# A change to a kernel

A Trainium2 kernel in raw Bass for eight cores. Each change is traced through the code before it is run; then its result is given, and at the end why.

## The inputs

From the reference program:

~~~python
D_MODEL = 1024
BATCH = 16
SEQ = 4096
DEPTH = 1
POOL_GROUPS = 4
POOL_WINDOWS = (2, 4, 8, 16)
POOL_WIDTH = D_MODEL // 2
POOL_GROUP_DIM = POOL_WIDTH // POOL_GROUPS
N_HEADS = 8
QK_NOPE_DIM = 128
QK_ROPE_DIM = 64
V_DIM = 128
Q_LORA = D_MODEL // 4
KV_LORA = D_MODEL // 8
QK_DIM = QK_NOPE_DIM + QK_ROPE_DIM
ROPE_THETA = 10000.0
Q_BLOCK = 128
D_FF = 4 * D_MODEL
EPS = 1e-6
IN_COLS = POOL_WIDTH + Q_LORA + KV_LORA + QK_ROPE_DIM + 2 * D_MODEL
SPLITS = tuple(np.cumsum([POOL_WIDTH, Q_LORA, KV_LORA, QK_ROPE_DIM, D_MODEL]).tolist())
def setup_inputs(seed: int = 0) -> dict:
    key = jax.random.key(seed)
    ks = jax.random.split(key, 24)
    L, D = DEPTH, D_MODEL
    def w(k, shape, fan_in):
        return jax.random.normal(k, shape, jnp.float32) * fan_in ** -0.5
    def gain(k, shape):
        return 1.0 + 0.01 * jax.random.normal(k, shape, jnp.float32)
    x = jax.random.normal(ks[0], (BATCH, SEQ, D), jnp.float32)
    offsets = jax.random.randint(ks[1], (BATCH, 1), 0, 1024, jnp.int32)
    positions = (jnp.arange(SEQ, dtype=jnp.int32)[None, :] + offsets).astype(jnp.int32)
    return {
        "x": x,
        "positions": positions,
        "g_mix": gain(ks[2], (L, D)),
        "w_in": w(ks[3], (L, D, IN_COLS), D),
        "b_gate": 0.01 * jax.random.normal(ks[4], (L, 2 * D), jnp.float32),
        "pool_w": w(ks[5], (L, POOL_GROUPS, POOL_GROUP_DIM, POOL_GROUP_DIM), POOL_GROUP_DIM),
        "pool_scale": gain(ks[6], (L, POOL_WIDTH)),
        "w_pool_proj": w(ks[7], (L, POOL_WIDTH, D), POOL_WIDTH),
        "g_q": gain(ks[8], (L, Q_LORA)),
        "w_uq": w(ks[9], (L, Q_LORA, N_HEADS * QK_DIM), Q_LORA),
        "g_kv": gain(ks[10], (L, KV_LORA)),
        "w_ukv": w(ks[11], (L, KV_LORA, N_HEADS * (QK_NOPE_DIM + V_DIM)), KV_LORA),
        "w_attn_proj": w(ks[12], (L, N_HEADS * V_DIM, D), N_HEADS * V_DIM),
        "w_out": w(ks[13], (L, D, D), D),
        "g_mlp": gain(ks[14], (L, D)),
        "w_mlp_in": w(ks[15], (L, D, D_FF), D),
        "w_mlp_out": w(ks[16], (L, D_FF, D), D_FF),
        "g_final": gain(ks[17], (D,)),
    }
~~~

## The kernel

This version passes the check below. Parts that the changes do not touch are left out, as marked.

~~~python
import math
import numpy as np
import concourse.bass as bass
import concourse.mybir as mybir
from concourse.bass_utils import run_bass_kernel_spmd
F32 = mybir.dt.float32
BF16 = mybir.dt.bfloat16
I32 = mybir.dt.int32
U8 = mybir.dt.uint8
ALU = mybir.AluOpType
AF = mybir.ActivationFunctionType
D = 1024
T = 512
NH = 8
NP = NH // 2
EPS = 1e-6
SCALE = 1.0 / math.sqrt(192.0)
NSLOT = 5
N_CORES = 8
C_GMIX, C_GMLP, C_GFIN, C_PSC, C_GQ, C_GKV, C_BG, C_INVF, C_SGN, C_EPS, NCOL = 0, 8, 16, 24, 28, 30, 31, 47, 48, 49, 50
HOST_PIECES = ([("z", i) for i in range(5)] + [("g", i) for i in range(8)] + [("wqr", 0)]
               + [("wo", i) for i in range(4)] + [("w1", i) for i in range(16)] + [("w2", i) for i in range(16)])
MADE_PIECES = [("wqa", 0)] + [("wpp", i) for i in range(2)] + [("wvo", i) for i in range(4)]
WSC = {p: i for i, p in enumerate(HOST_PIECES + MADE_PIECES)}
ZSETS = [[4, 5], [6, 7], [8], [0, 1], [2, 3]]
ZORDER = [4, 5, 6, 7, 8, 0, 1, 2, 3]
def lhs_piece(W, colsets):
    K = W.shape[0]
    kc = K // 128
    out = np.zeros((128, 2048), np.float32)
    blocks = [W[:, cs].reshape(kc, 128, 128).transpose(1, 0, 2) for cs in colsets]
    arr = np.stack(blocks, axis=1).reshape(128, -1)
    out[:, : arr.shape[1]] = arr
    return out
def host_prep(inp):
# ... lines 36 to 97 left out
    invcnt = np.tile((1.0 / np.arange(1, 17, dtype=np.float32))[None, :], (128, 1)).astype(np.float32)
    return dict(wst=wst, A1=A1, A2=A2, A3=A3, A4=A4, poolwt=poolwt, wpp=wpp, cols=cols, ident=ident, tri=tri,
                invcnt=invcnt)
def build(nseq=2, nch=8):
    S_LEN = nch * T
    NTOK = nseq * S_LEN
    NCHUNK = nseq * nch
    nc = bass.Bass("TRN2", target_bir_lowering=False)
    x_d = nc.dram_tensor("x", [NCHUNK, 128, 8 * T], F32, kind="ExternalInput").ap()
    pos_d = nc.dram_tensor("pos", [1, NTOK], I32, kind="ExternalInput").ap()
    wst_d = nc.dram_tensor("wst", [len(HOST_PIECES), 128, 2048], F32, kind="ExternalInput").ap()
    A1_d = nc.dram_tensor("A1", [128, 2048], F32, kind="ExternalInput").ap()
    A2_d = nc.dram_tensor("A2", [128, 1024], F32, kind="ExternalInput").ap()
    A3_d = nc.dram_tensor("A3", [128, 1024], F32, kind="ExternalInput").ap()
    A4_d = nc.dram_tensor("A4", [128, 8192], F32, kind="ExternalInput").ap()
    poolwt_d = nc.dram_tensor("poolwt", [128, 512], F32, kind="ExternalInput").ap()
    wpp_d = nc.dram_tensor("wpp", [128, 4096], F32, kind="ExternalInput").ap()
    cols_d = nc.dram_tensor("cols", [128, NCOL], F32, kind="ExternalInput").ap()
    ident_d = nc.dram_tensor("ident", [128, 128], F32, kind="ExternalInput").ap()
    tri_d = nc.dram_tensor("tri", [128, 128], F32, kind="ExternalInput").ap()
    invcnt_d = nc.dram_tensor("invcnt", [128, 16], F32, kind="ExternalInput").ap()
    out_d = nc.dram_tensor("out", [NCHUNK, 128, 8 * T], F32, kind="ExternalOutput").ap()
    wsc_d = nc.dram_tensor("wsc", [len(WSC), 128, 2048], BF16).ap()
    ctxs = []
    def sb(name, shape, dt):
        cm = nc.sbuf_tensor(name, shape, dt)
        ctxs.append(cm)
        return cm.__enter__()
    def ps(name, shape, dt):
        cm = nc.psum_tensor(name, shape, dt)
        ctxs.append(cm)
        return cm.__enter__()
    def sem(name):
        cm = nc.semaphore("s_" + name)
        ctxs.append(cm)
        return cm.__enter__()
    ring = sb("ring", [128, NSLOT * 2048], BF16)
    X = [sb("X%d" % i, [128, 8, T], F32) for i in range(2)]
# ... lines 136 to 164 left out
    banks = [psS[:, i, :] for i in range(4)] + [psO[:, i, :] for i in range(2)] + [psJ[:, i, :] for i in range(2)]
    def V(t, off, nbytes, dt):
        return t[:, off:off + nbytes].bitcast(dt)
    fT = V(fTu, 0, 32768, BF16).rearrange("p (g t) -> p g t", g=32)
    uT = V(fTu, 0, 8448, F32).rearrange("p (g t) -> p g t", g=4)
# ... lines 170 to 177 left out
    PT = [V(PTu, 2048 * i, 2048, BF16).rearrange("p (e t) -> p e t", e=2) for i in range(4)]
    NPT = 4
# ... lines 180 to 191 left out
    poolwts = V(rbufu, 4096, 1024, BF16).rearrange("p (g c) -> p g c", g=4)
    A1s = hT2[:, 0:4, :].rearrange("p a (b r) -> p (a b) r", r=256)
    A2s = hT2[:, 4:6, :].rearrange("p a (b c) -> p (a b) c", c=128)
    A3s = hT2[:, 6:8, :].rearrange("p a (b c) -> p (a b) c", c=128)
    wppf = gts[:].rearrange("p a t -> p (a t)").bitcast(F32).rearrange("p (g n) -> p g n", g=4)
    wppb = X[1][:, 0:4, :].rearrange("p a t -> p (a t)").bitcast(BF16).rearrange("p (g n) -> p g n", g=4)
    wpps = X[1][:, 4:8, :].rearrange("p a t -> p (a t)").bitcast(BF16).rearrange("p (q j g m) -> p q j g m", q=2, j=4, g=4)
    zdst = [uT[:, g, 16:528] for g in range(4)] + [cq[:, 0, :], cq[:, 1, :], ckv, kr, krs]
    def col(i):
        return cols[:, i:i + 1]
    class Eng:
        def __init__(self, e):
            self.e, self.met, self.held = e, {}, None
        def wait_ge(self, sem, val):
            if val <= self.met.get(sem.name, 0):
                return
            self.met[sem.name] = val
            if self.held:
                self.e.wait_ge(*self.held)
            self.held = (sem, val)
        def flush(self):
            if self.held:
                self.e.wait_ge(*self.held)
            self.held = None
            return self.e
        def go(self, ins):
            held, self.held = self.held, None
            if held:
                ins._wait_ge(*held)
            return ins
    pe, dve, act, pool, sp = Eng(nc.tensor), Eng(nc.vector), Eng(nc.scalar), Eng(nc.gpsimd), Eng(nc.sync)
    xsem, osem, psem = sem("x"), sem("out"), sem("pos")
    rsem = [sem("ring%d" % s) for s in range(NSLOT)]
    GROUP = {"z": 1, "g": 2, "wqr": 1, "wo": 4, "w1": 4, "w2": 4, "wqa": 1, "wpp": 2, "wvo": 4}
    gsem = {(k, i): sem("w_%s%d" % (k, i)) for k, i in HOST_PIECES + MADE_PIECES if i % GROUP[k] == 0}
    csem = {(k, i): gsem[(k, i - i % GROUP[k])] for k, i in HOST_PIECES + MADE_PIECES}
    s_cols, s_inv, s_ident, s_tri, s_poolw, s_wppf = [sem(n) for n in
        ("cols", "invcnt", "ident", "tri", "poolwt", "wpp_in")]
    s_A1, s_A2, s_A3, s_A4 = sem("A1"), sem("A2"), sem("A3"), [sem("A4_%d" % i) for i in range(4)]
    s_const, s_bgh = sem("const"), sem("bgh")
    s_wqam, s_wqae, s_wvm, s_wvD, s_wvA = [sem(n) for n in ("wqa_mm", "wqa_ev", "wvo_mm", "wvo_evD", "wvo_evA")]
    s_wpsc, s_wpm, s_wpe = sem("wpp_scaled"), sem("wpp_mm"), sem("wpp_ev")
    zmm, zA, zD = sem("z_mm"), sem("z_evA"), sem("z_evD")
    sqs, ssqmm, lnq, rst = sem("lat_sq"), sem("lat_mm"), sem("lat_ln"), sem("lat_rstd")
    gmm, gev = sem("gate_mm"), sem("gate_ev")
    posd, s_posi, phas, phsub, trig = sem("posf"), sem("posi"), sem("phase"), sem("phase_sub"), sem("trig")
    cqns, ckvns, ktr, ckvt = sem("cqn"), sem("ckvn"), sem("ktr_mm"), sem("ckvtok")
    kts, kt2s, krd = sem("kt1"), sem("kt2"), sem("kr")
    qamm, qaA, qaD = sem("qabs_mm"), sem("qabs_evA"), sem("qabs_evD")
    qrmm, rts, qrs = sem("qr_mm"), sem("rt"), sem("qr")
    halos, padd, pst, pxt, hcp, dadd, dxt, dhc = [sem(n) for n in
        ("halo_in", "pool_addP", "pooled", "pool_edgeP", "halo_outP", "pool_addD", "pool_edgeD", "halo_outD")]
    smm, exps, pvmm, esad, finmm, fln, frc, ocA, ocD, ots = [sem(n) for n in
        ("s_mm", "exp", "pv_mm", "esum", "fin_mm", "fin_ln", "fin_rec", "o_evA", "o_evD", "oT")]
    gpl, gvo, gtt, yts = sem("gp_mm"), sem("gv_mm"), sem("gate_mul"), sem("yT")
    womm, woad = sem("wo_mm"), sem("x_add")
    n1sq, n1mm, n1ln, n1rs, n1h = [sem("n1_" + n) for n in ("sq", "mm", "ln", "rstd", "h")]
    n2sq, n2mm, n2ln, n2rs, n2h = [sem("n2_" + n) for n in ("sq", "mm", "ln", "rstd", "h")]
    nfsq, nfmm, nfln, nfrs, nfo = [sem("nf_" + n) for n in ("sq", "mm", "ln", "rstd", "out")]
    m1mm, rel, fsD, fsP = sem("m1_mm"), sem("relu"), sem("fT_D"), sem("fT_P")
    m2mm, m2ad = sem("m2_mm"), sem("x_add2")
    NKB = [4 * (ci % nch) + 4 for ci in range(NCHUNK)]
    NU = [NP * n for n in NKB]
    U0 = [sum(NU[:ci]) for ci in range(NCHUNK + 1)]
    TAIL = (8, 24)
    def mlp_upto(ci, u):
        return (512 - sum(TAIL)) * (u + 1) // NU[ci] if 1 <= ci < NCHUNK else 0
    def mlp1_done(m):
        return min(m, 256) // 8
    def mlp2_done(m):
        return max(m - 256, 0) // 32
    def slot_items(ci):
        out = []
        for u in range(NU[ci]):
            p, kb = divmod(u, NKB[ci])
            out.append(("s", u))
            if p >= 1 and kb == min(2, NKB[ci] - 1):
                out.append(("f", p - 1))
            if u == NU[ci] // 4 and ci + 1 < NCHUNK:
                out.append(("n", 0))
        out.append(("f", NP - 1))
        return out
    ITEMS = [slot_items(ci) for ci in range(NCHUNK)]
    SLOT = [{it: k % 2 for k, it in enumerate(ITEMS[ci])} for ci in range(NCHUNK)]
    P1JOBS = ([("z", n) for n in range(5)] + [("n2", 0)] + [("z", n) for n in range(5, 9)] + [("ss", 0), ("ss", 1)]
              + [("g", n) for n in range(8)] + [("kt", 0)] + [("qa", h) for h in range(8)]
              + [("g", n) for n in range(8, 12)] + [("qr", n) for n in range(8)] + [("g", n) for n in range(12, 16)])
    P1BANK = {j: k % 8 for k, j in enumerate(P1JOBS)}
    PIECES = []
    for ci in range(NCHUNK + 1):
        if ci < NCHUNK:
            PIECES += [(ci, "z", i) for i in range(5)] + [(ci, "g", i) for i in range(4)] + [(ci, "wqa", 0)]
            PIECES += [(ci, "g", 4), (ci, "g", 5), (ci, "wqr", 0), (ci, "g", 6), (ci, "g", 7)]
        if ci >= 1:
            PIECES += [(ci, "w1", i) for i in range(16)] + [(ci, "w2", i) for i in range(16)]
        if ci < NCHUNK:
            PIECES += [(ci, "wpp", 0), (ci, "wvo", 0), (ci, "wvo", 1), (ci, "wpp", 1), (ci, "wvo", 2), (ci, "wvo", 3)]
            PIECES += [(ci, "wo", i) for i in range(4)]
    PAT = {p: g for g, p in enumerate(PIECES)}
    def z_out(n, ci):
        return (zD, 5 * ci + n // 2 + 1) if n % 2 == 0 else (zA, 4 * ci + n // 2 + 1)
    def qabs_out(h, ci):
        return (qaA, 4 * ci + h // 2 + 1) if h % 2 == 0 else (qaD, 4 * ci + h // 2 + 1)
    def ft_out(fc, ci):
        return (fsP, 10 * ci + fc // 3 + 1) if fc % 3 == 2 else (fsD, 22 * ci + fc + 1 - (fc + 1) // 3)
    def piece_free(g):
        ci, kind, i = PIECES[g]
        if kind == "z":
            return zmm, 9 * ci + [2, 4, 5, 7, 9][i]
        if kind == "g":
            return gmm, 16 * ci + 2 * i + 2
        if kind == "wqa":
            return qamm, 8 * ci + 8
        if kind == "wqr":
            return qrmm, 8 * ci + 8
        if kind == "w1":
            return m1mm, 32 * (ci - 1) + 2 * i + 2
        if kind == "w2":
            return m2mm, 16 * (ci - 1) + i + 1
        if kind == "wpp":
            return gpl, 8 * ci + 4 * i + 4
        if kind == "wvo":
            return gvo, 8 * ci + 2 * i + 2
        return womm, 8 * ci + 2 * i + 2
    def load_x_norm(ci):
        if ci >= 3:
            sp.wait_ge(osem, 16 * (ci - 2))
        if ci == 1:
            sp.wait_ge(n1h, 8)
        sp.flush().dma_start(out=X[max(ci - 1, 0) % 2][:].rearrange("p a t -> p (a t)"), in_=x_d[ci]).then_inc(xsem, 16)
    def load_x_residual(ci):
        if ci + 1 < NCHUNK:
            sp.wait_ge(n1h, 8 * (ci + 2))
        else:
            sp.wait_ge(osem, 16 * (ci - 1))
        sp.flush().dma_start(out=X[ci % 2][:].rearrange("p a t -> p (a t)"), in_=x_d[ci]).then_inc(xsem, 16)
    def x_norm_in(ci):
        return xsem, 16 * (2 * ci if ci else 1)
    def x_residual_in(ci):
        return xsem, 16 * (2 * ci + 3 if ci + 1 < NCHUNK else 2 * NCHUNK)
    def load_pos(ci):
        if ci >= 1:
            sp.wait_ge(yts, 8 * ci)
        sp.flush().dma_start(out=posi, in_=pos_d[0:1, ci * T:(ci + 1) * T].partition_broadcast(128)).then_inc(psem, 16)
    def store(ci):
        sp.wait_ge(nfo, 8 * ci + 8)
        sp.flush().dma_start(out=out_d[ci], in_=X[ci % 2][:].rearrange("p a t -> p (a t)")).then_inc(osem, 16)
    def load_piece(g):
        s = g % NSLOT
        if g >= NSLOT:
            sp.wait_ge(*piece_free(g - NSLOT))
        sp.wait_ge(csem[PIECES[g][1:]], 16 * GROUP[PIECES[g][1]])
        sp.flush().dma_start(out=ring[:, s * 2048:(s + 1) * 2048], in_=wsc_d[WSC[PIECES[g][1:]]]).then_inc(rsem[s], 16)
    def sp_program():
        load_x_norm(0)
# ... lines 347 to 361 left out
        for g, (ci, kind, i) in enumerate(PIECES):
            load_piece(g)
            if (kind, i) == ("z", 4) and ci + 1 < NCHUNK:
                load_x_norm(ci + 1)
            if (ci == 0 and (kind, i) == ("wpp", 0)) or (1 <= ci < NCHUNK and (kind, i) == ("w2", 8)):
                load_x_residual(ci)
            if (kind, i) == ("wo", 3):
# ... lines 369 to 375 left out
    def take(b, gives):
        if b in freed_by:
            pe.wait_ge(*freed_by[b])
        freed_by[b] = gives
    def piece(ci, kind, i):
        g = PAT[(ci, kind, i)]
        s = g % NSLOT
        pe.wait_ge(rsem[s], 16 * (g // NSLOT + 1))
        return ring[:, s * 2048:(s + 1) * 2048]
    def chain(b, lhs, rhs, done):
        n = len(lhs)
        for k in range(n):
            ins = pe.go(nc.tensor.matmul(out=banks[b], lhsT=lhs[k], rhs=rhs[k], start=(k == 0), stop=(k == n - 1)))
        ins.then_inc(done, 1)
    def pe_z(ci, n):
        zp = [0, 0, 1, 1, 2, 3, 3, 4, 4][n]
        j = ZSETS[zp].index(ZORDER[n])
        b = P1BANK[("z", n)]
        take(b, z_out(n, ci))
        rv = piece(ci, "z", zp).rearrange("p (j k m) -> p j k m", j=2, k=8)
        pe.wait_ge(n1h, 8 * ci + 8)
        chain(b, [rv[:, j, kc, :] for kc in range(8)], [hT1[:, kc, :] for kc in range(8)], zmm)
    def pe_gate(ci, n):
        b = P1BANK[("g", n)]
        take(b, (gev, 16 * ci + n + 1))
        gv = piece(ci, "g", n // 2).rearrange("p (j k m) -> p j k m", j=2, k=8)
        chain(b, [gv[:, n % 2, kc, :] for kc in range(8)], [hT1[:, kc, :] for kc in range(8)], gmm)
    def pe_n1_sum(ci, b):
        pe.wait_ge(s_const, 1)
        pe.wait_ge(n1sq, 4 * ci + 4)
        chain(b, [onesb[:]] * 8, [sqA[:, kc, :] for kc in range(8)], n1mm)
    def pe_n2_sum(ci):
        b = P1BANK[("n2", 0)]
        take(b, (n2ln, ci + 1))
        pe.wait_ge(n2sq, 4 * ci + 4)
        chain(b, [onesb[:]] * 8, [sqB[:, kc, :] for kc in range(8)], n2mm)
    def pe_nf_sum(ci, b):
        take(b, (nfln, ci + 1))
        pe.wait_ge(nfsq, 4 * ci + 4)
        chain(b, [onesb[:]] * 8, [sqA[:, kc, :] for kc in range(8)], nfmm)
    def pe_latent_sums(ci):
        for i, sl in enumerate(((0, 1), (2,))):
            b = P1BANK[("ss", i)]
            take(b, (lnq, 2 * ci + i + 1))
            pe.wait_ge(sqs, 2 * ci + i + 1)
            chain(b, [onesb[:] for _ in sl], [sq[:, k, :] for k in sl], ssqmm)
    def pe_ktrans(ci):
        c = ci % nch
        b = P1BANK[("kt", 0)]
        take(b, (ckvt, ci + 1))
        pe.wait_ge(ckvns, ci + 1)
        for i in range(4):
            ins = pe.go(nc.tensor.transpose(out=banks[b].bitcast(BF16)[:, i * 128:(i + 1) * 128],
                        in_=ckvnT[:, c * T + i * 128:c * T + (i + 1) * 128], identity=identb[:]))
        ins.then_inc(ktr, 1)
    def pe_qabs(ci):
        wv = piece(ci, "wqa", 0).rearrange("p (k h c) -> p k h c", k=2, h=8)
        pe.wait_ge(cqns, 2 * ci + 2)
        for h in range(NH):
            b = P1BANK[("qa", h)]
            take(b, qabs_out(h, ci))
            chain(b, [wv[:, rc, h, :] for rc in range(2)], [cqnT[:, rc, :] for rc in range(2)], qamm)
    def pe_qr(ci):
        wv = piece(ci, "wqr", 0).rearrange("p (j k m) -> p j k m", j=8, k=2)
        for n in range(8):
            j, i = divmod(n, 2)
            b = P1BANK[("qr", n)]
            take(b, (rts, 8 * ci + n + 1))
            chain(b, [wv[:, 4 * i + j, rc, :] for rc in range(2)], [cqnT[:, rc, :] for rc in range(2)], qrmm)
    def pe_mlp(ci, m):
        if m < 256:
            fc, kc = divmod(m, 8)
            b = 6 + fc % 2
            if kc == 0:
                take(b, (rel, 32 * ci + fc + 1))
                pe.wait_ge(n2h, 8 * ci + 8)
            rv = piece(ci + 1, "w1", fc // 2).rearrange("p (j k m) -> p j k m", j=2, k=8)
            ins = pe.go(nc.tensor.matmul(out=banks[b], lhsT=rv[:, fc % 2, kc, :], rhs=hT2[:, kc, :], start=(kc == 0),
                        stop=(kc == 7)))
            if kc == 7:
                ins.then_inc(m1mm, 1)
        else:
            d, kc = divmod(m - 256, 32)
            b = 6 + d % 2
            if kc == 0:
                take(b, (m2ad, 8 * ci + d + 1))
            if d == 0:
                pe.wait_ge(*ft_out(kc, ci))
            rv = piece(ci + 1, "w2", 2 * d + kc // 16).rearrange("p (k m) -> p k m", k=16)
            ins = pe.go(nc.tensor.matmul(out=banks[b], lhsT=rv[:, kc % 16, :], rhs=fT[:, kc, :], start=(kc == 0),
                        stop=(kc == 31)))
            if kc % 16 == 15:
                ins.then_inc(m2mm, 1)
    def pe_attention(ci):
        c = ci % nch
        nkb = NKB[ci]
        u0 = U0[ci]
        items = iter(ITEMS[ci])
        def scores(u):
            p, kb = divmod(u, nkb)
            off = max(0, kb - 4 * c) * 128
            b = 2 * SLOT[ci][("s", u)]
            for e in range(2):
                take(b + e, (exps, u0 + u + 1))
                pe.wait_ge(*qabs_out(2 * p + e, ci))
            if kb == 0:
                pe.wait_ge(qrs, 4 * ci + p + 1)
            if u == 0:
                pe.wait_ge(krd, ci + 1)
                pe.wait_ge(ckvt, ci + 1)
                pe.wait_ge(s_const, 2)
            for e in range(2):
                pe.go(nc.tensor.matmul(out=banks[b + e][:, off:512], lhsT=ckvnT[:, kb * 128:(kb + 1) * 128],
                      rhs=qabs[:, 2 * p + e, off:512], start=True, stop=False))
                if kb >= 4 * c:
                    pe.go(nc.tensor.matmul(out=banks[b + e][:, off:off + 128], lhsT=identb[:], rhs=maskb[:],
                          start=False, stop=False))
            for e in range(2):
                ins = pe.go(nc.tensor.matmul(out=banks[b + e][:, off:512],
                            lhsT=kr2[64 * e:64 * e + 64, kb * 128:(kb + 1) * 128],
                            rhs=qr[64 * e:64 * e + 64, p, off:512], start=False, stop=True))
            ins.then_inc(smm, 1)
        def row_sums(p):
            b = 2 * SLOT[ci][("f", p)]
            for e in range(2):
                take(b + e, (fln, NP * ci + p + 1))
            pe.wait_ge(s_const, 3)
            pe.wait_ge(esad, u0 + (p + 1) * nkb)
            for e in range(2):
                ins = pe.go(nc.tensor.matmul(out=banks[b + e], lhsT=onesf[:], rhs=esum[p % 2][:, e, :], start=True,
                            stop=True))
            ins.then_inc(finmm, 1)
        def upto(last):
            for kind, i in items:
                if kind == "s":
                    scores(i)
                elif kind == "f":
                    row_sums(i)
                else:
                    b = 2 * SLOT[ci][("n", 0)]
                    take(b, (n1ln, ci + 2))
                    take(b + 1, (n1ln, ci + 2))
                    pe_n1_sum(ci + 1, b)
                if (kind, i) == last:
                    return
        upto(("s", 0))
        for u in range(NU[ci]):
            p, kb = divmod(u, nkb)
            off = max(0, kb - 4 * c) * 128
            if u + 1 < NU[ci]:
                upto(("s", u + 1))
            for m in range(mlp_upto(ci, u - 1) if u else 0, mlp_upto(ci, u)):
                pe_mlp(ci - 1, m)
            if kb == 0:
                take(4, (ocA, NP * ci + p + 1))
                take(5, (ocD, NP * ci + p + 1))
            pe.wait_ge(exps, u0 + u + 1)
            for e in range(2):
                ins = pe.go(nc.tensor.matmul(out=banks[4 + e][:, off:512], lhsT=ckvtok[:, kb, :],
                            rhs=PT[(u0 + u) % NPT][:, e, off:512], start=(kb == 0), stop=(kb == nkb - 1)))
            ins.then_inc(pvmm, 1)
        if ci:
            for m in range(512 - sum(TAIL), 512 - TAIL[1]):
                pe_mlp(ci - 1, m)
        upto(("f", NP - 1))
        if ci:
            for m in range(512 - TAIL[1], 512):
                pe_mlp(ci - 1, m)
    def pe_gate_phase(ci):
        for mc in range(8):
            b0, b1 = 2 * (mc % 4), 2 * (mc % 4) + 1
            wpv = piece(ci, "wpp", mc // 4).rearrange("p (j g m) -> p j g m", j=4, g=4)
            take(b0, (gtt, 16 * ci + 2 * mc + 1))
            chain(b0, [wpv[:, mc % 4, g, :] for g in range(4)], [pooledT[:, g, :] for g in range(4)], gpl)
            wvv = piece(ci, "wvo", mc // 2).rearrange("p (j h m) -> p j h m", j=2, h=8)
            take(b1, (gtt, 16 * ci + 2 * mc + 2))
            pe.wait_ge(ots, NP * ci + NP)
            chain(b1, [wvv[:, mc % 2, h, :] for h in range(8)], [oT[:, h, :] for h in range(8)], gvo)
            if mc == 3 and ci >= 1:
                pe_nf_sum(ci - 1, 0)
    def pe_wout(ci):
        for d in range(8):
            wv = piece(ci, "wo", d // 2).rearrange("p (j k m) -> p j k m", j=2, k=8)
            take(d, (woad, 8 * ci + d + 1))
            for k in range(8):
                pe.wait_ge(yts, 8 * ci + k + 1)
                ins = pe.go(nc.tensor.matmul(out=banks[d], lhsT=wv[:, d % 2, k, :], rhs=yT[:, k, :], start=(k == 0),
                            stop=(k == 7)))
            ins.then_inc(womm, 1)
    def pe_program():
        pe.wait_ge(s_A1, 16)
        pe.wait_ge(s_A2, 16)
        for n in range(4):
            rc, hg = divmod(n, 2)
            take(n, (s_wqae, n + 1))
            for i in range(4):
                ins = pe.go(nc.tensor.matmul(out=banks[n][:, i * 128:(i + 1) * 128],
                            lhsT=A1s[:, hg * 4 + i, rc * 128:(rc + 1) * 128], rhs=A2s[:, hg * 4 + i, :],
                            start=True, stop=True))
            ins.then_inc(s_wqam, 1)
        pe.wait_ge(s_poolw, 16)
        for n in range(8):
            g, nh = divmod(n, 2)
            b = (4 + n) % 8
            take(b, (s_wpe, n + 1))
            pe.wait_ge(s_wpsc, g + 1)
            pe.go(nc.tensor.matmul(out=banks[b], lhsT=poolwts[:, g, :], rhs=wppb[:, g, nh * 512:(nh + 1) * 512],
                  start=True, stop=True)).then_inc(s_wpm, 1)
        pe.wait_ge(s_A3, 16)
        for q in range(4):
            pe.wait_ge(s_A4[q], 16)
        for n in range(16):
            h, nh = divmod(n, 2)
            b = (4 + n) % 8
            take(b, (s_wvD if (h + nh) % 2 == 0 else s_wvA, h + 1))
            pe.go(nc.tensor.matmul(out=banks[b], lhsT=A3s[:, h, :], rhs=A4s[:, h, nh * 512:(nh + 1) * 512],
                  start=True, stop=True)).then_inc(s_wvm, 1)
        take(0, (n1ln, 1))
        pe_n1_sum(0, 0)
        pe.wait_ge(s_ident, 16)
        for ci in range(NCHUNK):
            for n in range(5):
                pe_z(ci, n)
            if ci >= 1:
                pe_n2_sum(ci - 1)
            for n in range(5, 9):
                pe_z(ci, n)
# ... lines 603 to 607 left out
            for n in range(8, 12):
                pe_gate(ci, n)
            pe_qr(ci)
            for n in range(12, 16):
                pe_gate(ci, n)
            pe_attention(ci)
            pe_gate_phase(ci)
            pe_wout(ci)
        pe_n2_sum(NCHUNK - 1)
        for m in range(512):
            pe_mlp(NCHUNK - 1, m)
        pe_nf_sum(NCHUNK - 1, 0)
    def act_z(ci, n):
        zi = ZORDER[n]
        if zi < 4:
            act.wait_ge(halos, ci + 1)
        act.wait_ge(zmm, 9 * ci + n + 1)
        act.go(nc.scalar.activation(out=zdst[zi], in_=banks[P1BANK[("z", n)]], func=AF.Copy)).then_inc(zA, 1)
    def act_gate(ci, n):
        mc, i = divmod(n, 2)
        if ci == 0:
            act.wait_ge(s_bgh, 1)
            act.wait_ge(s_wpsc, 4)
        else:
            act.wait_ge(gtt, 16 * ci)
        act.wait_ge(gmm, 16 * ci + n + 1)
        act.go(nc.scalar.activation(out=gts[:, 8 * i + mc, :], in_=banks[P1BANK[("g", n)]], func=AF.Tanh,
               scale=0.5, bias=bgh[:, 8 * i + mc:8 * i + mc + 1])).then_inc(gev, 1)
    def act_rstd(src, mm, k, ln, rs_):
        act.wait_ge(mm, k + 1)
        act.go(nc.scalar.activation(out=rstdn[:], in_=src, func=AF.Ln, scale=1.0 / D, bias=col(C_EPS))).then_inc(ln, 1)
        act.wait_ge(ln, k + 1)
        act.go(nc.scalar.activation(out=rstdn[:], in_=rstdn[:], func=AF.Exp, scale=-0.5)).then_inc(rs_, 1)
    def act_n2_squares(ci):
        for k in range(4):
            act.wait_ge(woad, 8 * ci + 2 * k + 2)
            act.go(nc.scalar.activation(out=sqB[:, 2 * k:2 * k + 2, :], in_=X[ci % 2][:, 2 * k:2 * k + 2, :],
                   func=AF.Square)).then_inc(n2sq, 1)
    def act_nf_squares(ci):
        for k in range(4):
            act.wait_ge(m2ad, 8 * ci + 2 * k + 2)
            act.go(nc.scalar.activation(out=sqA[:, 2 * k:2 * k + 2, :], in_=X[ci % 2][:, 2 * k:2 * k + 2, :],
                   func=AF.Square)).then_inc(nfsq, 1)
    def act_relu(ci, fc):
        if fc >= 3:
            act.wait_ge(*ft_out(fc - 3, ci))
        act.wait_ge(m1mm, 32 * ci + fc + 1)
        act.go(nc.scalar.activation(out=rbuf[fc % 3], in_=banks[6 + fc % 2], func=AF.Relu)).then_inc(rel, 1)
    def act_attention(ci):
        c = ci % nch
        nkb = NKB[ci]
        u0 = U0[ci]
        items = iter(ITEMS[ci])
        def upto(last):
            for kind, i in items:
                b = 2 * SLOT[ci][(kind, i)]
                if kind == "s":
                    off = max(0, i % nkb - 4 * c) * 128
                    if u0 + i >= NPT:
                        act.wait_ge(pvmm, u0 + i + 1 - NPT)
                        act.wait_ge(esad, u0 + i + 1 - NPT)
                    act.wait_ge(smm, u0 + i + 1)
                    act.go(nc.scalar.activation(out=PT[(u0 + i) % NPT][:, :, off:512], in_=psS[:, b:b + 2, off:512],
                           func=AF.Exp, scale=SCALE)).then_inc(exps, 1)
                elif kind == "f":
                    n = NP * ci + i
                    if n >= 1:
                        act.wait_ge(ots, n)
                    act.wait_ge(finmm, n + 1)
                    act.go(nc.scalar.activation(out=rs, in_=psS[:, b:b + 2, :], func=AF.Ln)).then_inc(fln, 1)
                    act.wait_ge(fln, n + 1)
                    act.go(nc.scalar.activation(out=rs, in_=rs, func=AF.Exp, scale=-1.0)).then_inc(frc, 1)
                else:
                    act_rstd(banks[b], n1mm, ci + 1, n1ln, n1rs)
                if (kind, i) == last:
                    return
        upto(("s", 0))
        for u in range(NU[ci]):
            p, kb = divmod(u, nkb)
            if u + 1 < NU[ci]:
                upto(("s", u + 1))
            for fc in range(mlp1_done(mlp_upto(ci, u - 1) if u else 0), mlp1_done(mlp_upto(ci, u))):
                act_relu(ci - 1, fc)
            if kb == nkb - 1:
                n = NP * ci + p
                if n >= 1:
                    act.wait_ge(ots, n)
                act.wait_ge(pvmm, u0 + u + 1)
                act.go(nc.scalar.activation(out=osb[:, 0, :], in_=banks[4], func=AF.Copy)).then_inc(ocA, 1)
        upto(("f", NP - 1))
    def act_program():
        for n in range(16):
            h, nh = divmod(n, 2)
            if (h + nh) % 2 == 1:
                act.wait_ge(s_wvm, n + 1)
                act.go(nc.scalar.activation(out=stg[:, 2 * nh:2 * nh + 2, :, h, :],
                       in_=banks[(4 + n) % 8].rearrange("p (q j m) -> p q j m", q=2, j=2), func=AF.Copy
                       )).then_inc(s_wvA, 1)
        act.wait_ge(s_cols, 16)
        act_rstd(banks[0], n1mm, 0, n1ln, n1rs)
        act.wait_ge(csem[("wvo", 0)], 64)
        for ci in range(NCHUNK):
            act_z(ci, 1)
            act_z(ci, 3)
            act.wait_ge(zD, 5 * ci + 1)
            act.wait_ge(zA, 4 * ci + 1)
            if ci:
                act.wait_ge(ots, NP * ci)
            act.go(nc.scalar.activation(out=sq[:, 0:2, :], in_=cq[:, :, :], func=AF.Square)).then_inc(sqs, 1)
            act.wait_ge(zD, 5 * ci + 2)
            act.go(nc.scalar.activation(out=sq[:, 2, :], in_=ckv, func=AF.Square)).then_inc(sqs, 1)
            act_z(ci, 5)
            act_z(ci, 7)
            if ci:
                act_rstd(banks[P1BANK[("n2", 0)]], n2mm, ci - 1, n2ln, n2rs)
            for i, n in enumerate((256, 128)):
                act.wait_ge(ssqmm, 2 * ci + i + 1)
                act.go(nc.scalar.activation(out=rstd[:, i, :], in_=banks[P1BANK[("ss", i)]], func=AF.Ln,
                       scale=1.0 / n, bias=col(C_EPS))).then_inc(lnq, 1)
                act.wait_ge(lnq, 2 * ci + i + 1)
                act.go(nc.scalar.activation(out=rstd[:, i, :], in_=rstd[:, i, :], func=AF.Exp, scale=-0.5
                       )).then_inc(rst, 1)
            for n in range(4):
                act_gate(ci, n)
            for i, tv in enumerate((ts_, tc_)):
                act.wait_ge(phsub, 2 * ci + i + 1)
                act.go(nc.scalar.activation(out=tv, in_=tv, func=AF.Sin,
                       scale=(col(C_SGN) if i == 0 else float(2 * np.pi * (1 - 1e-6))))).then_inc(trig, 1)
            for n in range(4, 8):
                act_gate(ci, n)
            for h in range(0, NH, 2):
                act.wait_ge(qamm, NH * ci + h + 1)
                act.go(nc.scalar.activation(out=qabs[:, h, :], in_=banks[P1BANK[("qa", h)]], func=AF.Copy
                       )).then_inc(qaA, 1)
            for n in range(8, 16):
                act_gate(ci, n)
            act.wait_ge(qrs, 4 * ci + 4)
            act.wait_ge(cqns, 2 * ci + 2)
            act.wait_ge(ckvns, ci + 1)
            act.wait_ge(krd, ci + 1)
            act_attention(ci)
            if ci:
                act_nf_squares(ci - 1)
                act_rstd(banks[0], nfmm, ci - 1, nfln, nfrs)
            act.wait_ge(gvo, 8 * ci + 8)
            act_n2_squares(ci)
            if ci:
                act.wait_ge(nfo, 8 * ci)
        act_rstd(banks[P1BANK[("n2", 0)]], n2mm, NCHUNK - 1, n2ln, n2rs)
        for fc in range(32):
            act_relu(NCHUNK - 1, fc)
        act_nf_squares(NCHUNK - 1)
        act_rstd(banks[0], nfmm, NCHUNK - 1, nfln, nfrs)
    def dve_h(dst, ci, xb, k, gcol, done):
        dve.go(nc.vector.scalar_tensor_tensor(out=dst[:, k, :], in0=X[xb][:, k, :], scalar=col(gcol + k),
               in1=rstdn[:], op0=ALU.mult, op1=ALU.mult)).then_inc(done, 1)
    def dve_z(ci, n):
        zi = ZORDER[n]
        if zi < 4:
            dve.wait_ge(halos, ci + 1)
        dve.wait_ge(zmm, 9 * ci + n + 1)
        dve.go(nc.vector.tensor_copy(out=zdst[zi], in_=banks[P1BANK[("z", n)]])).then_inc(zD, 1)
    def pooled_of(ci, g, last):
        dve.go(nc.vector.scalar_tensor_tensor(out=pooledT[:, g, :], in0=last[:, 16:528], scalar=1.0 / 2 ** (g + 1),
               in1=uT[:, g, 16:528], op0=ALU.mult, op1=ALU.subtract)).then_inc(pst, 1)
    def dve_pool_group(ci, g):
        w = 2 ** (g + 1)
        n0 = 3 * ci + (0 if g == 0 else 1)
        src = uT[:, g, :]
        bufs = [sAD, sBD]
        dve.wait_ge(*z_out(5 + g, ci))
        if g == 1:
            dve.wait_ge(pst, 4 * ci + 3)
            if ci % nch == 0:
                dve.wait_ge(dxt, (ci // nch) * 4 + 2)
        for k in range(g + 1):
            sh, lo = 2 ** k, 2 ** (k + 1) - 1
            if k:
                dve.wait_ge(dadd, n0 + k)
            dve.go(nc.vector.tensor_tensor(out=bufs[k % 2][:, lo:528], in0=src[:, lo:528], in1=src[:, lo - sh:528 - sh],
                   op=ALU.add)).then_inc(dadd, 1)
            src = bufs[k % 2]
        dve.wait_ge(dadd, n0 + g + 1)
        pooled_of(ci, g, src)
        if ci % nch == 0:
            other = bufs[(g + 1) % 2]
            n = (ci // nch) * 4 + 2 * g
            if ci == 0:
                dve.wait_ge(s_inv, 16)
            dve.go(nc.vector.tensor_tensor(out=other[:, 0:w - 1], in0=src[:, 16:16 + w - 1], in1=invcnt[:, 0:w - 1],
                   op=ALU.mult)).then_inc(dxt, 1)
            dve.wait_ge(pst, 4 * ci + 3 + g)
            dve.wait_ge(dxt, n + 1)
            dve.go(nc.vector.tensor_tensor(out=pooledT[:, g, 0:w - 1], in0=other[:, 0:w - 1],
                   in1=uT[:, g, 16:16 + w - 1], op=ALU.subtract)).then_inc(dxt, 1)
        dve.go(nc.vector.tensor_copy(out=halo[:, 16 * g:16 * (g + 1)], in_=uT[:, g, 512:528])).then_inc(dhc, 1)
    def dve_qr(ci, j):
        n = 4 * ci + j
        if n >= 1:
            dve.wait_ge(qrs, n)
        for i, (rt, tv) in enumerate(((rt1, tc_), (rt2, ts_))):
            dve.wait_ge(qrmm, 8 * ci + 2 * j + i + 1)
            dve.go(nc.vector.tensor_tensor(out=rt, in0=banks[P1BANK[("qr", 2 * j + i)]], in1=tv, op=ALU.mult
                   )).then_inc(rts, 1)
    def dve_mlp_square(ci, fc):
        if fc % 3 != 2:
            dve.wait_ge(rel, 32 * ci + fc + 1)
            dve.go(nc.vector.tensor_tensor(out=fT[:, fc, :], in0=rbuf[fc % 3], in1=rbuf[fc % 3], op=ALU.mult
                   )).then_inc(fsD, 1)
    def dve_mlp_add(ci, d):
        Xd = X[ci % 2][:, d, :]
        dve.wait_ge(m2mm, 16 * ci + 2 * d + 2)
        dve.go(nc.vector.tensor_tensor(out=Xd, in0=banks[6 + d % 2], in1=Xd, op=ALU.add)).then_inc(m2ad, 1)
    def dve_nf(ci, k):
        dve.wait_ge(nfrs, ci + 1)
        dve.wait_ge(m2ad, 8 * ci + k + 1)
        dve_h(X[ci % 2], ci, ci % 2, k, C_GFIN, nfo)
    def dve_attention(ci):
        c = ci % nch
        nkb = NKB[ci]
        u0 = U0[ci]
        u_n1 = NU[ci] // 4 + 1
        u_fin = min(3, nkb - 1)
        def normalise(p):
            n = NP * ci + p
            dve.wait_ge(ocA, n + 1)
            dve.wait_ge(ocD, n + 1)
            dve.wait_ge(frc, n + 1)
            dve.go(nc.vector.tensor_tensor(out=oT[:, 2 * p:2 * p + 2, :], in0=osb, in1=rs, op=ALU.mult)).then_inc(ots, 1)
        def mlp(m0, m1):
            for fc in range(mlp1_done(m0), mlp1_done(m1)):
                dve_mlp_square(ci - 1, fc)
            for d in range(mlp2_done(m0), mlp2_done(m1)):
                dve_mlp_add(ci - 1, d)
        for u in range(NU[ci]):
            p, kb = divmod(u, nkb)
            off = max(0, kb - 4 * c) * 128
            es, pt = esum[p % 2], PT[(u0 + u) % NPT]
            dve.wait_ge(exps, u0 + u + 1)
            if kb == 0:
                if NP * ci + p >= 2:
                    dve.wait_ge(finmm, NP * ci + p - 1)
                dve.go(nc.vector.tensor_copy(out=es, in_=pt)).then_inc(esad, 1)
            else:
                dve.wait_ge(esad, u0 + u)
                dve.go(nc.vector.tensor_tensor(out=es[:, :, off:512], in0=es[:, :, off:512], in1=pt[:, :, off:512],
                       op=ALU.add)).then_inc(esad, 1)
            if p >= 1 and kb == u_fin:
                normalise(p - 1)
            mlp(mlp_upto(ci, u - 1) if u else 0, mlp_upto(ci, u))
            if kb == nkb - 1:
                n = NP * ci + p
                if n >= 1:
                    dve.wait_ge(ots, n)
                dve.wait_ge(pvmm, u0 + u + 1)
                dve.go(nc.vector.tensor_copy(out=osb[:, 1, :], in_=banks[5])).then_inc(ocD, 1)
            if ci + 1 < NCHUNK and u_n1 <= u < u_n1 + 4:
                dve.wait_ge(n1rs, ci + 2)
                for k in range(2 * (u - u_n1), 2 * (u - u_n1) + 2):
                    dve_h(hT1, ci + 1, ci % 2, k, C_GMIX, n1h)
        normalise(NP - 1)
        if ci:
            mlp(512 - sum(TAIL), 512)
    def dve_program():
        nc.vector.memset(onesb[:], 1.0).then_inc(s_const, 1)
        dve.wait_ge(s_tri, 16)
        dve.go(nc.vector.tensor_scalar(out=maskb[:], in0=trib[:], scalar1=-1.0, scalar2=30000.0, op0=ALU.add,
               op1=ALU.mult)).then_inc(s_const, 1)
        nc.vector.memset(onesf[:], 1.0).then_inc(s_const, 1)
        dve.wait_ge(s_cols, 16)
        dve.go(nc.vector.tensor_scalar(out=bgh[:], in0=cols[:, C_BG:C_BG + 16], scalar1=0.5, scalar2=None,
               op0=ALU.mult)).then_inc(s_bgh, 1)
        dve.wait_ge(s_wppf, 16)
        for g in range(4):
            dve.go(nc.vector.tensor_scalar(out=wppb[:, g, :], in0=wppf[:, g, :], scalar1=col(C_PSC + g), scalar2=None,
                   op0=ALU.mult)).then_inc(s_wpsc, 1)
        for n in range(4):
            rc, hg = divmod(n, 2)
            dve.wait_ge(s_wqam, n + 1)
            dve.go(nc.vector.tensor_copy(out=wqas[:, rc, hg * 4:(hg + 1) * 4, :],
                   in_=banks[n].rearrange("p (h c) -> p h c", h=4))).then_inc(s_wqae, 1)
        for n in range(8):
            g, nh = divmod(n, 2)
            dve.wait_ge(s_wpm, n + 1)
            dve.go(nc.vector.tensor_copy(out=wpps[:, nh, :, g, :],
                   in_=banks[(4 + n) % 8].rearrange("p (j m) -> p j m", j=4))).then_inc(s_wpe, 1)
        for n in range(16):
            h, nh = divmod(n, 2)
            if (h + nh) % 2 == 0:
                dve.wait_ge(s_wvm, n + 1)
                dve.go(nc.vector.tensor_copy(out=stg[:, 2 * nh:2 * nh + 2, :, h, :],
                       in_=banks[(4 + n) % 8].rearrange("p (q j m) -> p q j m", q=2, j=2))).then_inc(s_wvD, 1)
        dve.wait_ge(*x_norm_in(0))
        dve.wait_ge(n1rs, 1)
        for k in range(8):
            dve_h(hT1, 0, 0, k, C_GMIX, n1h)
        dve.wait_ge(csem[("wvo", 0)], 64)
        for ci in range(NCHUNK):
            c = ci % nch
# ... lines 907 to 958 left out
            for mc in range(8):
                for i in range(2):
# ... lines 961 to 964 left out
                    dve.go(nc.vector.scalar_tensor_tensor(out=t12[mc % 2][i], in0=gts[:, 8 * i + mc, :], scalar=1.0,
                           in1=banks[2 * (mc % 4) + i], op0=ALU.add, op1=ALU.mult)).then_inc(gtt, 1)
                if ci and mc >= 4:
                    dve_nf(ci - 1, 2 * (mc - 4))
                    dve_nf(ci - 1, 2 * (mc - 4) + 1)
# ... lines 970 to 1015 left out
    def pool_n1_squares(ci):
        pool.wait_ge(*x_norm_in(ci))
        xb = max(ci - 1, 0) % 2
        if ci >= 3:
            pool.wait_ge(nfmm, ci - 2)
        if ci >= 1:
            pool.wait_ge(n1mm, ci)
        for k in range(4):
            pool.go(nc.gpsimd.tensor_tensor(out=sqA[:, 2 * k:2 * k + 2, :], in0=X[xb][:, 2 * k:2 * k + 2, :],
                    in1=X[xb][:, 2 * k:2 * k + 2, :], op=ALU.mult)).then_inc(n1sq, 1)
    def pool_mlp_square(ci, fc):
        if fc % 3 == 2:
            pool.wait_ge(rel, 32 * ci + fc + 1)
            pool.go(nc.gpsimd.tensor_tensor(out=fT[:, fc, :], in0=rbuf[fc % 3], in1=rbuf[fc % 3], op=ALU.mult
                    )).then_inc(fsP, 1)
# ... lines 1031 to 1045 left out
        for ci in range(NCHUNK):
# ... lines 1047 to 1100 left out
_CACHE = {}
def kernel(**inputs):
    x = np.asarray(inputs["x"], np.float32)
    pos = np.asarray(inputs["positions"], np.int32)
    B, SL, _ = x.shape
# ... lines 1106 to 1124 left out
~~~

## The check

Each version is built for the chip and then run in the instruction-level simulator with its race detector on. The run must end, and the outputs must be finite and agree with the reference within bounds. A version can fail by a data race, a semaphore race, a deadlock, NaN or inf, wrong values, a read of memory that it has not written, or a refusal by the build. The simulator fills memory that was never written with NaN and refuses most reads of bytes that still belong to an earlier tile. The race detector takes semaphore waits and drains, with what follows from them, as order. Queue order serves between TensorE's matmuls and transposes, except in the row-tile case below; on another engine it does not order a compute instruction's write after an earlier compute instruction's read, whatever the distance. It also counts as data races, when nothing orders them, two engines on one PSUM bank and 32-partition quadrant, reads included; two matmuls from different row tiles of one tiling mode into one bank and quadrant; and two Pool instructions in which different Q7 cores both read or both write the same 16 partitions, the cores being counted from each operand's start partition. A wait on an engine's compute instruction covers its earlier compute instructions. Most reads of SBUF or PSUM bytes last written under another tensor's name are refused, padding included.

## Change 1, to the kernel above

~~~diff
--- before.py
+++ after.py
@@ -265,9 +265,9 @@
         for u in range(NU[ci]):
             p, kb = divmod(u, NKB[ci])
             out.append(("s", u))
-            if p >= 1 and kb == min(2, NKB[ci] - 1):
+            if p >= 1 and kb == 3:
                 out.append(("f", p - 1))
-            if u == NU[ci] // 4 and ci + 1 < NCHUNK:
+            if u == NU[ci] // 4 + 1 and ci + 1 < NCHUNK:
                 out.append(("n", 0))
         out.append(("f", NP - 1))
         return out
@@ -490,6 +490,13 @@
                 if kb >= 4 * c:
                     pe.go(nc.tensor.matmul(out=banks[b + e][:, off:off + 128], lhsT=identb[:], rhs=maskb[:],
                           start=False, stop=False))
+            if u % 2:
+                rotary(u - 1)
+                rotary(u)
+        def rotary(u):
+            p, kb = divmod(u, nkb)
+            off = max(0, kb - 4 * c) * 128
+            b = 2 * SLOT[ci][("s", u)]
             for e in range(2):
                 ins = pe.go(nc.tensor.matmul(out=banks[b + e][:, off:512],
                             lhsT=kr2[64 * e:64 * e + 64, kb * 128:(kb + 1) * 128],
@@ -518,12 +525,12 @@
                     pe_n1_sum(ci + 1, b)
                 if (kind, i) == last:
                     return
-        upto(("s", 0))
+        upto(("s", 1))
         for u in range(NU[ci]):
             p, kb = divmod(u, nkb)
             off = max(0, kb - 4 * c) * 128
-            if u + 1 < NU[ci]:
-                upto(("s", u + 1))
+            if u % 2 == 0 and u + 2 < NU[ci]:
+                upto(("s", u + 3))
             for m in range(mlp_upto(ci, u - 1) if u else 0, mlp_upto(ci, u)):
                 pe_mlp(ci - 1, m)
             if kb == 0:
@@ -681,11 +688,11 @@
                     act_rstd(banks[b], n1mm, ci + 1, n1ln, n1rs)
                 if (kind, i) == last:
                     return
-        upto(("s", 0))
+        upto(("s", 1))
         for u in range(NU[ci]):
             p, kb = divmod(u, nkb)
-            if u + 1 < NU[ci]:
-                upto(("s", u + 1))
+            if u % 2 == 0 and u + 2 < NU[ci]:
+                upto(("s", u + 3))
             for fc in range(mlp1_done(mlp_upto(ci, u - 1) if u else 0), mlp1_done(mlp_upto(ci, u))):
                 act_relu(ci - 1, fc)
             if kb == nkb - 1:
@@ -826,8 +833,8 @@
         c = ci % nch
         nkb = NKB[ci]
         u0 = U0[ci]
-        u_n1 = NU[ci] // 4 + 1
-        u_fin = min(3, nkb - 1)
+        u_n1 = NU[ci] // 4 + 2
+        u_fin = 3
         def normalise(p):
             n = NP * ci + p
             dve.wait_ge(ocA, n + 1)
~~~

### Trace

1. The diff, hunk by hunk.
 - `slot_items`: ("f", p-1) moves from after kb = 2 to after kb = 3; ("n", 0) moves from after u = NU//4 to after u = NU//4 + 1. `SLOT` parity follows (banks 0-1 or 2-3).
 - `scores`: the rotary matmuls and the `smm` increment move to `rotary`, called for u-1 and u when u is odd.
 - `pe_attention` loop: prefetch by pairs, `upto(("s", 1))`, then `upto(("s", u + 3))` at even u with u + 2 < NU.
 - `act_attention` loop: the same schedule of `upto`.
 - `dve_attention`: `u_n1` = NU//4 + 2, `u_fin` = 3.

2. Item order. For ci = 0, c = 0, NKB = 4, NU = 16. An "f" follows u = 7, 11, 15 (kb = 3 of p = 1, 2, 3), and "n" follows u = 4 + 1 = 5. ITEMS[0] is s0..s5, n, s6, s7, f0, s8..s11, f1, s12..s15, f2, f3. The slots alternate: s0..s5 take 0,1,0,1,0,1; n 0; s6 1; s7 0; f0 1; s8 0; s9 1; s10 0; s11 1; f1 0; s12 1; s13 0; s14 1; s15 0; f2 1; f3 0. Could another item fall between an even s and its odd partner? Every NKB is a multiple of 4, so kb = 3 is an odd u and NU//4 + 1 = NKB + 1 is odd too. Both insertions come after odd u, and each pair holds two different slots.

3. The split accumulation. For pair (0, 1), `scores(0)` writes banks 0-1 with `start=True`, `scores(1)` banks 2-3, then `rotary(0)` and `rotary(1)` add into the same four banks. Does a start in another bank clear bits for the first? The Trainium skill's PSUM page limits a first matmul's clearing to the bank holding its output and the quadrants written, so banks 2-3 leave banks 0-1 alone. The partial sums survive.

 Row tiles: in `rotary`, e = 0 reads partitions 0-63 and e = 1 reads 64-127, into banks b and b+1. Two half-height row tiles never share a bank here. `smm` is on the last matmul, e = 1, of each unit, and PE increments it in order u-1, u, so ACT's `act.wait_ge(smm, u0 + i + 1)` still names the right unit. The rotary inputs: `pe.wait_ge(qrs, 4 * ci + p + 1)` stands in `scores` at kb = 0 and `krd` at u = 0, ahead of the rotary calls.

4. Prefetch against PT buffers. At ACT's u = 0, `upto(("s", 3))` writes PT 2 and PT 3 with no wait for ci = 0, since u0 + i < 4. At u = 2 it reaches s5: s4 waits for `pvmm` ≥ 1 and `esad` ≥ 1, s5 for 2 of each. PE issues PV 0 and PV 1 in its iterations 0 and 1, before its own u = 2 call. DVE adds units 0 and 1 on its own. No cycle in these first trips, and four buffers are enough because each reuse waits for both readers.

 Bank reuse: PE's `scores(2)` at u = 0 takes banks 0-1 and waits for `exps` 1; `scores(3)` waits for `exps` 2. ACT already produced both from `upto(("s", 1))`. These close.

5. The n item at ci = 0. It follows s5, and `upto` returns on s5 at u = 2, so n is run at u = 4 by `upto(("s", 7))` on PE and ACT. DVE asks for `n1rs` ≥ 2 at u = 6. ACT's n waits for `n1mm` from PE's u = 4 iteration. PE needs PV 3, whose exp ACT issued at u = 0, and `n1sq` from Pool, whose body is printed for `pool_n1_squares`; its place in `pool_program` is left out. DVE has no wait on n before u = 6, so nothing in the printed order loops here.

6. The f items, a middle trip. f0 follows s7. At u = 4, `upto(("s", 7))` returns at s7, so f0 waits until u = 6, whose `upto(("s", 9))` runs f0, s8, s9. PE's row sums need `esad` ≥ 4, met by DVE's unit 3. ACT then gives `fln`, `frc` 1. At ACT's u = 7 (kb = nkb - 1) the copy to `osb[:, 0, :]` waits `act.wait_ge(ots, n)` with n = 1. DVE's u = 7 gives that by `normalise(0)`, needing `frc` ≥ 1, already issued. Likewise f1 after s11 is run at u = 10 by `upto(("s", 13))`, ahead of the u = 11 wait for `ots` ≥ 2. Both close because a later pair still exists to pull the f item.

7. The last trip: what pulls f2? f2 follows s15. At u = 12, 12 + 2 < 16, so `upto(("s", 15))` runs f1's successors s14 and s15 and returns on s15. At u = 14 the guard `u + 2 < NU[ci]` is 16 < 16, false. At u = 15 the parity test is false. So f2 is left for `upto(("f", NP - 1))` after the loop, on both PE and ACT.

8. Does anything inside ACT's loop need f2 first? At u = 15, p = 3, kb = 3 = nkb - 1, so n = 3, and ACT performs `act.wait_ge(ots, n)` for `ots` ≥ 3 before its copy. `ots` is incremented only by `normalise`, once per p: `normalise(0)` at DVE's u = 7, `normalise(1)` at u = 11, `normalise(2)` at u = 15 (kb == u_fin = 3). The third increment waits `dve.wait_ge(frc, n + 1)` = 3. The third `frc` is ACT's own Exp in item f2, which stands after this copy in ACT's program.

 So ACT waits for DVE's `normalise(2)`, and DVE waits for an ACT instruction behind ACT's wait. PE may go on to `row_sums(2)` after PV 15, with `esad` ≥ 12 satisfied, but `finmm` alone does not give `frc`.

9. Could `Eng.met` drop that wait? ACT's earlier largest `ots` wait is 2 (at u = 11). 3 is larger, so the wait is kept; the following `pvmm` wait pushes it out as its own wait instruction. ScalarE's queue is in order, and the Trainium skill calls ACT's queue strict FIFO, so f2 cannot run ahead.

 In the code before, f2 followed kb = 2 (u = 14) and was pulled by `upto(("s", 15))` at u = 14, ahead of the wait at u = 15; that margin is what the move loses.

10. Other chunks. With nkb = 8, f2 follows u = 27 and is pulled at u = 26, well before u = 31. Only nkb = 4 chunks (ci a multiple of nch) meet the cycle, and ci = 0 is the first chunk of every build.

11. Remaining places: `esum` reuse waits `finmm` for the pair two back; at u = 8 `finmm` ≥ 1 comes from f0, run at u = 6. At u = 12 it needs `finmm` ≥ 2 from f1, run by PE at u = 10. `rs` is guarded by `ots` in the f item. No unordered access shows in these places before u = 15. Omitted lines of Pool and SP cannot supply `frc`, which only `act_attention` increments.

12. Weighing: the split accumulation and the four-buffer prefetch hold. The cycle at ci = 0, u = 15 between ACT's `ots` ≥ 3 and DVE's `frc` ≥ 3 is certain on every schedule. The forecast is a deadlock in the first chunk's attention.

Verdict before the run: it deadlocks (chance of passing: 3 in 100).

### Result

The version deadlocked.

~~~text
DeadlockException: Deadlock detected!
simulate(): machine quiescent with 22 timeline(s) still parked — deadlock:
  core 0 I-111: parked on SemWait { wait: SyncWait { sync_type: semaphore, id: 198, ant_name: Some("s_gp_mm"), wait_mode: sem_ge_imm, wait_value: Some(4), wait_reg: None }, receive_overhead_ns: 0 }
  core 0 I-13648: parked on SemWait { wait: SyncWait { sync_type: semaphore, id: 193, ant_name: Some("s_fin_ln"), wait_mode: sem_ge_imm, wait_value: Some(4), wait_reg: None }, receive_overhead_ns: 29 }
  core 0 I-2123: parked on SemWait { wait: SyncWait { sync_type: semaphore, id: 200, ant_name: Some("s_gate_mul"), wait_mode: sem_ge_imm, wait_value: Some(2), wait_reg: None }, receive_overhead_ns: 35 }
[cut]
~~~

## Trying a fix

Steps 7 and 8 found this: `s_fin_ln` 4 parks PE's first gate `take` on f3's bank, `s_gp_mm` 4 parks SP's ring reload, and `s_gate_mul` 2 likely parks a left-out consumer. The message is cut. f2 needs an odd place the prefetch still reaches: kb 1.

~~~diff
--- before.py
+++ after.py
@@ -266,5 +266,5 @@
             p, kb = divmod(u, NKB[ci])
             out.append(("s", u))
-            if p >= 1 and kb == 3:
+            if p >= 1 and kb == 1:
                 out.append(("f", p - 1))
             if u == NU[ci] // 4 + 1 and ci + 1 < NCHUNK:
~~~

With four key blocks f2 now follows s13, so `upto(("s", 15))` runs it at u = 12 on PE and ACT, before ACT waits for `ots` 3. Pairs keep both slots; f0 and n now stand together after an odd unit, which still leaves them apart. Row sums need only `esad` of finished units. The risk is a race or wait in the paired prefetch that the deadlock hid, perhaps in left-out Pool lines; the printed waits close in the other chunks. Chance of passing: 88 in 100.

The patched version passed the check.

By the loop's guard ("f", 2) at kb = 1 is pulled at u = 12. The run shows that the cycle is gone and that the check finds no second fault behind it; the patched version was not run on a chip. The message as printed shows only waits that stand behind the cycle: the waits of ACT for `ots` 3 and of DVE for `frc` 3 are read from the code, and the one-line patch bears them out. It cures the fault. It gives up the `kb == 3` place in all chunks, though only those with `NKB` 4 needed a move, so row sums are asked for two units earlier. The consumer of `s_gate_mul` rests on left-out lines.

## Why change 1 failed

The rule that decides comes from the code: a wait must not need, directly or through other engines, an instruction that stands behind it in the same engine's queue. Here f2 is issued only after the loop, and the wait for `ots` 3 stands inside it. On ScalarE's strict FIFO queue, as the Trainium skill's PSUM page has it, a chip would hang too, though it was not run. Before the change the f item stood after kb = 2, which with `NKB` 4 is one unit ahead of the `osb` copy, and prefetch by single units pulled it first. Prefetch by single units would not have saved the new place: with f2 after s15, the old guard `u + 1 < NU[ci]` is false at u = 15 as well.

The trace in hindsight. Step 8 decided it, on step 7's finding about what the last trip pulls. A phrase of step 4 is false. It says "writes PT 2 and PT 3 with no wait"; those exps still wait for `smm` ≥ 3 and ≥ 4, and only the `pvmm` and `esad` waits are absent. These counts recheck: before the patch f0 and f1 are pulled at u = 6 and 10, and with `NKB` 8 f2 is pulled at u = 26. Step 5 left the place of `pool_n1_squares` in `pool_program` open; the patched version settles that for the simulator, and likewise the split accumulation of step 3 and the four-buffer prefetch of step 4. No second fault was named, and none showed.

To carry over. When a deferred item moves, or the prefetch that pulls it changes, check in every loop length, the shortest first, that each deferred item is still pulled before the same engine's wait on what follows from it. Run the last trip with the loop guard.
